# A change to a kernel

A Trainium2 kernel in raw Bass. Each change is traced through the code before it is run; then its result is given, and at the end why.

## The inputs

From the reference program:

~~~python
D_MODEL = 1024
BATCH = 1
SEQ = 512
DEPTH = 2
CHUNK = 64
N_A_LAYERS = max(1, DEPTH // 2)
N_B_LAYERS = DEPTH - N_A_LAYERS
CONV_WIDTH = 3
N_HEADS = 16
HEAD_DIM = D_MODEL // N_HEADS
Q_BLOCK = 128
PEER_HEADS = 8
PEER_N_KEYS = 128
PEER_N_EXPERTS = PEER_N_KEYS ** 2
PEER_D_KEY = 256
PEER_HALF = PEER_D_KEY // 2
PEER_TOPK = 16
PEER_TOKEN_BLOCK = 128
RMS_EPS = 1e-6
kernel_name = "yoco_shortconv_fox_peer_adaln"
_drawn_inputs = setup_inputs
def setup_inputs(seed: int = 0) -> dict:
    key = jax.random.key(seed)
    ks = jax.random.split(key, 23)
    d = D_MODEL
    nrm = jax.random.normal
    inv = d ** -0.5
    return {
        "x": nrm(ks[0], (BATCH, SEQ, d), jnp.float32),
        "c": nrm(ks[1], (BATCH, d), jnp.float32),
        "mix_norm": 1.0 + 0.05 * nrm(ks[2], (DEPTH, d), jnp.float32),
        "mix_ada_w": 0.2 * inv * nrm(ks[3], (DEPTH, d, 3 * d), jnp.float32),
        "mix_ada_b": 0.02 * nrm(ks[4], (DEPTH, 3 * d), jnp.float32),
        "ffn_norm": 1.0 + 0.05 * nrm(ks[5], (DEPTH, d), jnp.float32),
        "ffn_ada_w": 0.2 * inv * nrm(ks[6], (DEPTH, d, 3 * d), jnp.float32),
        "ffn_ada_b": 0.02 * nrm(ks[7], (DEPTH, 3 * d), jnp.float32),
        "a_w_in": inv * nrm(ks[8], (N_A_LAYERS, d, 3 * d), jnp.float32),
        "a_conv": (CONV_WIDTH ** -0.5) * nrm(ks[9], (N_A_LAYERS, CONV_WIDTH, d), jnp.float32),
        "a_w_out": inv * nrm(ks[10], (N_A_LAYERS, d, d), jnp.float32),
        "kv_norm": 1.0 + 0.05 * nrm(ks[11], (d,), jnp.float32),
        "kv_ada_w": 0.2 * inv * nrm(ks[12], (d, 2 * d), jnp.float32),
        "kv_ada_b": 0.02 * nrm(ks[13], (2 * d,), jnp.float32),
        "kv_w": inv * nrm(ks[14], (d, 2 * d + N_HEADS), jnp.float32),
        "f_bias": jax.random.uniform(ks[15], (N_HEADS,), jnp.float32, 2.0, 7.0),
        "b_w_q": inv * nrm(ks[16], (N_B_LAYERS, d, d), jnp.float32),
        "b_w_o": inv * nrm(ks[17], (N_B_LAYERS, d, d), jnp.float32),
        "peer_w_q": inv * nrm(ks[18], (DEPTH, d, PEER_HEADS * PEER_D_KEY), jnp.float32),
        "peer_sub_keys": (PEER_HALF ** -0.5) * nrm(ks[19], (DEPTH, PEER_HEADS, 2, PEER_N_KEYS, PEER_HALF), jnp.float32),
        "peer_u": inv * nrm(ks[20], (DEPTH, PEER_N_EXPERTS, d), jnp.float32),
        "peer_v": (PEER_HEADS ** -0.5) * nrm(ks[21], (DEPTH, PEER_N_EXPERTS, d), jnp.float32),
        "final_norm": 1.0 + 0.05 * nrm(ks[22], (d,), jnp.float32),
    }
def setup_inputs(seed=0):
    import zlib
    import numpy as np
    out = dict(_drawn_inputs(seed))
    spreads = {}
    factors = {'kv_norm': 3.706, 'kv_ada_b': 2.776}
    for name, (base, spread) in spreads.items():
        noise = np.random.default_rng([zlib.crc32(name.encode()), seed]).standard_normal(out[name].shape)
        drawn = base * np.exp(spread * noise) if base else spread * noise
        out[name] = __import__('jax').numpy.asarray(drawn.astype(out[name].dtype))
    for name, factor in factors.items():
        out[name] = (out[name] * factor).astype(out[name].dtype)
    return out
~~~

## The kernel

This version passes the check below. Parts that the changes do not touch are left out, as marked.

~~~python
from contextlib import ExitStack
import concourse.bass as bass
from concourse import mybir
ALU = mybir.AluOpType
ACT = mybir.ActivationFunctionType
F32 = mybir.dt.float32
U32 = mybir.dt.uint32
AX_X = mybir.AxisListType.X
P = 128
D = 1024
S = 512
NT = S // P
KB = D // P
HEADS = 16
HD = D // HEADS
# ... lines 16 to 21 left out
CW = 256
EPS = 1e-6
LOWEST = -3.0e38
FR = 112
N_ADA = (6 * D // CW, 8 * D // CW)
N_IN = 3 * D // CW
N_SQ = D // CW
# ... lines 29 to 35 left out
C_V = C_ADA1 + N_ADA[1]
C_KQ = C_V + N_SQ
# ... lines 38 to 43 left out
K_ID, K_MASK, K_IOTA, K_SEL, K_ONE = 0, 128, 256, 272, 288
K_COLS = 289
HALF = 4
BY_PE = 2
BY_DVE = HALF - BY_PE
STEPS = SLOTS // HALF
class Ticks:
    def __init__(self, eng, sem):
        self.eng, self.sem, self.n, self.turn, self.per, self.start = eng, sem, 0, None, 0, 0
# ... lines 53 to 55 left out
    def sync(self, back=0):
        n = self.n - back
        self.eng.wait_ge(self.sem, n if self.turn is None else self.turn * self.per + n)
    def enter(self, turn, per):
        self.turn, self.per, self.start = turn, per, self.n
    def leave(self, times):
        assert self.n - self.start == self.per, (self.n - self.start, self.per)
        self.n = self.start + self.per * times
        self.turn = None
def peeled(eng, times, body):
    body(0, True)
    if times > 1:
        with eng.Fori(1, times) as i:
            body(i, False)
def window(eng, turn, segments, ticks=None):
    at = 1
    for n, times, work, steps, *piece in segments:
        with eng.Fori(0, times) as k:
# ... lines 74 to 79 left out
        if ticks:
            ticks.leave(times)
        at += n * times
    assert at == STEPS // 2 - 1
def bass_trunk(nc, x, cT, consts, conv, f_w, f_bias, bias_rows, gains, keys, wstream, tables, out):
    with ExitStack() as ctx:
        def sb(name, shape, dt=F32):
            return ctx.enter_context(nc.sbuf_tensor(name, shape, dt))
        def sem(name):
            return ctx.enter_context(nc.semaphore(name))
        xs = sb("xs", [P, NT, D])
        hs = sb("hs", [P, NT, D])
        hT = sb("hT", [P, KB, S])
        rows = sb("rows", [P, 9, D])
        ring = sb("ring", [P, 16, D])
        wring = sb("wring", [P, 2, KB, CW])
        sc = sb("sc", [P, NT, LISTS, NK])
        kc = sb("kc", [P, K_COLS])
        cs = sb("cs", [P, 3, KB])
        sB = sb("sB", [P, KB, P])
        convs = sb("convs", [P, KB, 3])
# ... lines 101 to 113 left out
        diag = sb("diag", [P, 2, BY_PE, P])
        amax = sb("amax", [P, 2, NT])
        asum = sb("asum", [P, 2, NT])
        ainv = sb("ainv", [P, 2, NT])
        psum = ctx.enter_context(nc.psum_tensor("psum", [P, 8, 512], F32))
        ps = [psum[:, b, :] for b in range(8)]
        acc = psum[:, 6:8, :].rearrange("p a b -> p (a b)")
        acc_pe = psum[:, 4:6, :].rearrange("p a b -> p (a b)")
        ident = kc[:, K_ID:K_ID + P]
        mask = kc[:, K_MASK:K_MASK + P]
# ... lines 124 to 127 left out
        fw = ring[:, 13, 0:KB * FR].rearrange("p (k n) -> p k n", k=KB)
# ... lines 129 to 135 left out
        gT = hs[:].rearrange("p t n -> p (t n)").rearrange("p (k t) -> p k t", k=KB)
        hqT = ring[:, 0:4, :].rearrange("p a b -> p (a b)").rearrange("p (k t) -> p k t", k=KB)
        vs = ring[:, 4:8, :]
        kqs = ring[:, 11:13, :].rearrange("p a (b t) -> p a b t", b=2)
        scf = sc[:].rearrange("p a b c -> p (a b c)")
        cum = scf[0:FR, 0:512]
        aux_r = scf[0:FR, 512:1024]
# ... lines 143 to 148 stand in the diff
            def __init__(self, mem):
                def cut(a, b, **dims):
                    return mem[:, a:b].rearrange("p (l k) -> p l k", **dims) if dims else mem[:, a:b]
                self.cand = mem[:, 0:1024].rearrange("p (h a b) -> p h a b", h=4, a=TOPK)
                self.candf = cut(0, 1024, l=4)
                self.pick1, self.pick2 = cut(1024, 2048, k=TOPK), cut(0, 1024, k=TOPK)
                self.eq = cut(1024, 2048)
# ... lines 156 to 162 left out
        in_hT = Scratch(hT[:].rearrange("p a b -> p (a b)"))
# ... lines 164 to 168 left out
        w_used = [sem(f"w_used{s}") for s in range(2)]
# ... lines 170 to 180 left out
        n_tr = {n: sem(f"tr_{n}") for n in NORMS + ["att"]}
        n_hT = {n: sem(f"hT_{n}") for n in NORMS + ["att"]}
        c_out, cu_ok, g_ok = sem("c_out"), sem("cu_ok"), sem("g_ok")
        y_in = [sem(f"y_in{i}") for i in range(2)]
        q_mm = [sem(f"q_mm{i}") for i in range(2)]
        q_out = [sem(f"q_out{i}") for i in range(2)]
        s_done = [sem(f"s_done{i}") for i in range(2)]
# ... lines 188 to 193 stand in the diff
        r_d, r_e, r_ok = sem("r_d"), sem("r_e"), sem("r_ok")
        u_got = [sem(f"u_got{n}") for n in range(2)]
        v_got = [sem(f"v_got{n}") for n in range(2)]
        u_used = [sem(f"u_used{n}") for n in range(2)]
        v_used = [sem(f"v_used{n}") for n in range(2)]
        v_used_pe = [sem(f"v_used_pe{n}") for n in range(2)]
# ... lines 200 to 205 left out
        def w_ready(eng, n, i=0):
            eng.wait_ge(w_got[n % 2], 16 * (n // 2 + 1) + 16 * i)
        def w_done(eng, n, i=0):
            eng.wait_ge(w_used[n % 2], n // 2 + 1 + i)
        @block.sync
        def _(sp):
            def chunks(i, first):
                for s in range(2):
                    if not first:
                        sp.wait_ge(w_used[s], i)
                    sp.dma_start(wring[:, s].rearrange("p k n -> p (k n)"),
                                 wstream[2 * i + s]).then_inc(w_got[s], 16)
            peeled(sp, N_CHUNKS // 2, chunks)
# ... lines 219 to 222 left out
        def _(pe):
            def ada_pair(which, pair, i=0):
                for s in range(2):
                    w_ready(pe, (C_ADA0, C_ADA1)[which] + 2 * pair + s, i)
                    if pair:
                        pe.wait_ge(ada_out[which], 2 * i + (2 * pair - 1 + s))
                    for k in range(KB):
                        mm = pe.matmul(ps[s][:, 0:CW], sB[:, k, :], wring[:, s, k, :],
                                       start=(k == 0), stop=(k == KB - 1))
                    mm.then_inc(w_used[s], 1)
            def transposes(name, src, ready, tiles=range(NT)):
                for t in tiles:
                    ready(t)
                    for half in range(2):
# ... lines 237 to 239 left out
                        for j in range(4):
                            k = 4 * half + j
                            mm = pe.transpose(ps[b][:, j * P:(j + 1) * P], src[:, t, k * P:(k + 1) * P], ident)
                        mm.then_inc(n_tr[name], 1)
            def norm_T(name, tiles=range(NT)):
                transposes(name, hs, lambda t: pe.wait_ge(n_h[name], t + 1), tiles)
            def in_proj():
                pe.wait_ge(n_hT["mix0"], 2 * NT)
                pe.wait_ge(ada_out[0], N_ADA[0])
                def body(i, first):
                    for jp in range(2):
                        for third in range(3):
                            n = C_IN + 3 * jp + third
                            w_ready(pe, n, 3 * i)
                            if not (first and jp == 0):
                                s_free = (c_out, cu_ok, g_ok)[third]
                                pe.wait_ge(s_free, 4 * i + 2 * jp)
                            for jj in range(2):
                                for k in range(KB):
                                    mm = pe.matmul(ps[2 * third + jj], wring[:, n % 2, k, jj * P:(jj + 1) * P],
                                                   hT[:, k, :], start=(k == 0), stop=(k == KB - 1))
                            mm.then_inc(w_used[n % 2], 1)
                peeled(pe, 2, body)
            def project(src, c0, free):
                def body(i, first):
                    for s in range(2):
                        w_ready(pe, c0 + s, i)
                        for t in range(NT):
                            if not first:
                                pe.wait_ge(free, 4 * (2 * i + s - 2) + t + 1)
                            for k in range(KB):
                                mm = pe.matmul(ps[4 * s + t][:, 0:CW], src[:, k, t * P:(t + 1) * P],
                                               wring[:, s, k, :], start=(k == 0), stop=(k == KB - 1))
                        mm.then_inc(w_used[s], 1)
                peeled(pe, N_SQ // 2, body)
            def score_piece(L, rest, i, c, old=True, new=True, fresh=False):
                j, n = (4 * i + c) + LISTS * rest, S - P if rest else P
                qs = qs_rest if rest else qs_first
                if new:
                    if not (fresh and c < 2):
                        pe.wait_ge(q_out[L], j - 1)
                    w_ready(pe, C_PQ[L] + N_PQ * rest + c // 2, i)
                    for k in range(KB):
                        mm = pe.matmul(ps[c % 2][:, 0:n], wring[:, c // 2, k, c % 2 * P:(c % 2 + 1) * P],
                                       hT[:, k, rest * P:rest * P + n], start=(k == 0), stop=(k == KB - 1))
                    mm.then_inc(w_used[c // 2] if c % 2 else q_mm[L], 1)
                if old:
# ... lines 287 to 289 left out
                    for t in range(n // P):
                        mm = pe.matmul(ps[2 + c % 2][:, t * P:(t + 1) * P], qs[:, c % 2, t * P:(t + 1) * P],
                                       keyT[:, bass.ds((4 * i + c - 2) * NK, NK)], start=True, stop=True)
                    mm.then_inc(s_done[L], 1)
            def first_scores(L):
# ... lines 295 to 298 left out
                with pe.Fori(1, LISTS // 4) as i:
                    for c in range(4):
                        score_piece(L, 0, i, c)
                for c in range(2):
                    score_piece(L, 0, LISTS // 4, c, new=False)
            def rest_scores(L):
                return [(2, 1, None, 0, lambda k, c: score_piece(L, 1, k, c, old=c >= 2)),
                        (2, 3, None, 0, lambda k, c: score_piece(L, 1, k + 1, c)),
                        (1, 1, None, 0, lambda k, c: score_piece(L, 1, LISTS // 4, c, new=False)),
                        (1, 5, None, 0)]
            def forget():
                pe.wait_ge(n_hT["kv"], 2 * NT)
                pe.wait_ge(ld["fw"], 16)
                pe.wait_ge(ada_out[1], N_ADA[1])
                for k in range(KB):
                    mm = pe.matmul(ps[0][0:FR, :], fw[:, k, :], hT[:, k, :], start=(k == 0), stop=(k == KB - 1))
                mm.then_inc(f_done, 1)
# ... lines 316 to 378 stand in the diff
                    pe.wait_ge(v_got[n], 16 * HALF * (f + 1))
                    pe.wait_ge(diag_ok[n], BY_PE * (f + 1))
                    for j in range(BY_PE):
                        for c in range(2):
                            mm = pe.matmul(ps[4 + c], diag[:, n, j, :],
                                           ring[:, 8 + HALF * n + BY_DVE + j, c * 512:(c + 1) * 512],
                                           start=start and j == 0, stop=stop and j == BY_PE - 1,
                                           skip_group_check=True)
                    mm.then_inc(v_used_pe[n], 1)
                def turn(i, piece):
                    half(0, i + base)
                    if piece:
                        piece(0)
                    half(1, i + base)
# ... lines 393 to 396 left out
                half(0, base, start=True)
                half(1, base)
                window(pe, turn, segments)
                end = base + STEPS // 2 - 1
# ... lines 401 to 404 left out
            with pe.Fori(0, N_ADA[0] // 2 - 1) as i:
# ... lines 406 to 409 left out
            pe.wait_ge(g_ok, KB)
# ... lines 411 to 426 left out
            project(hT, C_V, v_out)
            norm_T("mix1")
            attention()
            pe.wait_ge(a_o, HEADS)
            transposes("att", hs, lambda t: None)
            pe.wait_ge(n_hT["att"], 2 * NT)
            project(hT, C_WO, y_in[1])
# ... lines 434 to 442 left out
        def _(act):
# ... lines 444 to 447 left out
            def ada_pair(which, c0, row0, i):
                for s in range(2):
                    w_done(act, c0 + s, i)
                    act.activation(flat_rows[:, bass.ds(row0 * D + (2 * i + s) * CW, CW)], ps[s][:, 0:CW],
                                   ACT.Copy).then_inc(ada_out[which], 1)
            def ada0(c0, n, row0):
                with act.Fori(0, n // 2) as i:
                    ada_pair(0, c0, row0, i)
            def copies(name, dst, tiles=range(NT)):
                for t in tiles:
                    for half in range(2):
                        b = 4 + 2 * (t % 2) + half
                        act.wait_ge(n_tr[name], 2 * t + half + 1)
                        act.activation(dst[:, 4 * half:4 * half + 4, t * P:(t + 1) * P],
                                       ps[b].rearrange("p (j t) -> p j t", j=4), ACT.Copy).then_inc(n_hT[name], 1)
            def norm(name, dst, x_sem, x_count, tiles=range(NT)):
                act.wait_ge(x_sem, x_count)
                for t in range(NT):
                    act.activation(hs[:, t, :], xs[:, t, :], ACT.Square,
                                   accum_out=stat[:, 0, t:t + 1]).then_inc(n_sq[name], 1)
# ... lines 468 to 471 left out
            def in_proj():
                def body(i, first):
                    for jp in range(2):
                        n = C_IN + 3 * jp
                        w_done(act, n, 3 * i)
                        if not (first and jp == 0):
                            act.wait_ge(cu_ok, 4 * i + 2 * jp)
                        for jj in range(2):
                            act.activation(c_s[:, jj, :], ps[jj], ACT.Copy).then_inc(c_out, 1)
                peeled(act, 2, body)
            def score_piece(L, rest, i, c, q=True, s=True, fresh=False):
                j, n = (4 * i + c) + LISTS * rest, S - P if rest else P
                qs = qs_rest if rest else qs_first
                if q:
                    b = (c - 1) % 2
                    if b:
                        w_done(act, C_PQ[L] + N_PQ * rest + (c - 2) // 2, i)
# ... lines 489 to 492 left out
                    act.activation(qs[:, b, 0:n], ps[b][:, 0:n], ACT.Copy).then_inc(q_out[L], 1)
                if s:
                    act.wait_ge(s_done[L], j - 2)
                    act.activation(sc[:, rest:rest + n // P, 4 * i + c - 3, :],
                                   ps[2 + (c - 3) % 2][:, 0:n].rearrange("p (t k) -> p t k", k=P),
                                   ACT.Copy).then_inc(s_out[L], 1)
            def first_scores(L):
                for c in range(4):
                    score_piece(L, 0, 0, c, q=c >= 1, s=c >= 3, fresh=True)
                with act.Fori(1, LISTS // 4) as i:
# ... lines 503 to 511 left out
            def soft(T):
                act.wait_ge(r_d, T + 1)
                act.activation(bd, bd, ACT.Exp).then_inc(r_e, 1)
            def gelus(T, segments, last=None):
                base = T * (STEPS // 2)
# ... lines 517 to 519 left out
                def spread(n, f, new=False):
                    act.wait_ge(coef_ok[n], f + 1)
                    if not new:
                        act.wait_ge(v_used_pe[n], f)
                    for j in range(BY_PE):
                        act.activation(diag[:, n, j, :], ident, ACT.Copy,
                                       scale=coef[:, n, BY_DVE + j:BY_DVE + j + 1]).then_inc(diag_ok[n], 1)
                def turn(i, piece, new=False):
                    spread(0, i + base, new)
                    half(1, i + base)
                    if piece:
                        piece(0)
                    spread(1, i + base, new)
                    half(0, i + (base + 1))
                    if piece:
                        piece(1)
                half(0, base)
                turn(0, None, T == 0)
                window(act, turn, segments)
                if last:
                    last()
                end = base + STEPS // 2 - 1
# ... lines 542 to 544 left out
            def forget():
                act.wait_ge(f_z, 1)
                me(act.activation(aux_r, cum, ACT.Abs))
                me.sync()
                me(act.activation(aux_b, aux_r, ACT.Exp, scale=-1.0))
                me.sync()
                act.activation(aux_r, aux_b, ACT.Ln, bias=one[0:FR, :]).then_inc(f_l, 1)
            def project_v():
                def body(i, first):
                    for s in range(2):
                        w_done(act, C_V + s, i)
                        for t in range(NT):
                            act.activation(vs[:, t, bass.ds((2 * i + s) * CW, CW)], ps[4 * s + t][:, 0:CW],
# ... lines 558 to 600 stand in the diff
            load(brow[:, 0:6, :], bias_rows[0:1, 0:6 * D].to_broadcast([P, 6 * D]).rearrange("p (r n) -> p r n", r=6), "bias0")
            load(gain[:, 0:2, :], gains[0:1, 0:2 * D].to_broadcast([P, 2 * D]).rearrange("p (r n) -> p r n", r=2), "gain0")
            load(convs[:], conv, "conv")
            load(keyT, keys[0], "keys0")
            load(fb[:], f_bias, "fb")
            act.wait_ge(ld["c"], 16)
            act.activation(cs[:, 1, :], cs[:, 0, :], ACT.Exp, scale=-1.0).then_inc(silu_e, 1)
# ... lines 608 to 610 left out
            norm("mix0", hT, ld["x"], 16)
            in_proj()
            norm("ffn0", hT, x_mix[0], 4 * N_SQ, [0])
            first_scores(0)
            copies("ffn0", hT, [1, 2, 3])
# ... lines 616 to 623 left out
            load(brow, bias_rows[0:1, 6 * D:14 * D].to_broadcast([P, 8 * D]).rearrange("p (r n) -> p r n", r=8), "bias1")
            load(gain, gains[0:1, 2 * D:5 * D].to_broadcast([P, 3 * D]).rearrange("p (r n) -> p r n", r=3), "gain1")
            load(fw, f_w, "fw")
            norm("kv", hT, x_ffn[0], NT)
# ... lines 628 to 631 left out
            norm("mix1", hqT, x_ffn[0], NT)
            attention()
            copies("att", hT)
            norm("ffn1", hT, x_mix[1], 4 * N_SQ, [0])
            first_scores(1)
            copies("ffn1", hT, [1, 2, 3])
# ... lines 638 to 640 left out
            load(rows[:, SHIFT, :], gains[0:1, 5 * D:6 * D].to_broadcast([P, D]), "gainf")
# ... lines 642 to 646 left out
        def _(dve):
            me = Ticks(dve, dv)
            def silu():
                dve.wait_ge(silu_e, 1)
                me(dve.tensor_scalar(cs[:, 2, :], cs[:, 1, :], 1.0, None, ALU.add))
                me.sync()
                me(dve.reciprocal(cs[:, 1, :], cs[:, 2, :]))
                me.sync()
                me(dve.tensor_tensor(cs[:, 2, :], cs[:, 0, :], cs[:, 1, :], ALU.mult))
                me.sync()
                dve.tensor_copy(sB[:], cs[:, 2, :].unsqueeze(2).to_broadcast([P, KB, P])).then_inc(silu_b, 1)
            def finish_rows(plan):
                for row, b, const, _ in plan:
                    me(dve.scalar_tensor_tensor(rows[:, row, :], rows[:, row, :], const, brow[:, b, :], ALU.add, ALU.add))
                me.sync()
                for row, _, _, g in plan:
                    if g is not None:
                        me(dve.tensor_tensor(rows[:, row, :], rows[:, row, :], gain[:, g, :], ALU.mult))
                me.sync()
            def norm(name, a_row, b_row):
                dve.wait_ge(n_sq[name], NT)
                dve.tensor_scalar(stat[:, 0, :], stat[:, 0, :], 1.0 / D, EPS, ALU.mult, ALU.add).then_inc(n_ms[name], 1)
                dve.wait_ge(n_rt[name], 1)
                me(dve.reciprocal(stat[:, 0, :], stat[:, 1, :]))
                me.sync()
                if name == "fin":
                    dve.wait_ge(ld["gainf"], 16)
                    for t in range(NT):
                        dve.scalar_tensor_tensor(xs[:, t, :], xs[:, t, :], stat[:, 0, t:t + 1], rows[:, SHIFT, :],
                                                 ALU.mult, ALU.mult).then_inc(y_ok, 1)
                    return
                for t in range(NT):
                    me(dve.scalar_tensor_tensor(hs[:, t, :], xs[:, t, :], stat[:, 0, t:t + 1], rows[:, a_row, :],
                                                ALU.mult, ALU.mult))
                    if t:
                        me.sync(1)
                        dve.tensor_tensor(hs[:, t - 1, :], hs[:, t - 1, :], rows[:, b_row, :], ALU.add).then_inc(n_h[name], 1)
                me.sync()
                dve.tensor_tensor(hs[:, NT - 1, :], hs[:, NT - 1, :], rows[:, b_row, :], ALU.add).then_inc(n_h[name], 1)
            def in_proj():
                me(dve.memset(cu[:, :, 0:2], 0.0))
                me.sync()
                def body(i, first):
                    for jp in range(2):
                        J = 4 * i + 2 * jp
                        n = C_IN + 3 * jp
                        me(dve.tensor_copy(taps[:], convs[:, bass.ds(J, 2), :]))
                        w_done(dve, n + 1, 3 * i)
                        for jj in range(2):
                            dve.wait_ge(c_out, J + jj + 1)
                            dve.tensor_tensor(cu[:, jj, 2:2 + S], ps[2 + jj], c_s[:, jj, :], ALU.mult).then_inc(cu_ok, 1)
                        dve.wait_ge(cu_ok, J + 2)
                        me.sync()
                        for jj in range(2):
                            me(dve.tensor_scalar(z_s[:, jj, :], cu[:, jj, 0:S], taps[:, jj, 0:1], None, ALU.mult))
                        for w in (1, 2):
                            for jj in range(2):
                                me.sync(1)
                                me(dve.scalar_tensor_tensor(z_s[:, jj, :], cu[:, jj, w:w + S], taps[:, jj, w:w + 1],
                                                            z_s[:, jj, :], ALU.mult, ALU.add))
                        w_done(dve, n + 2, 3 * i)
                        me.sync()
                        for jj in range(2):
                            dve.tensor_tensor(gT[:, bass.ds(J + jj, 1), :].squeeze(1), ps[4 + jj], z_s[:, jj, :],
                                              ALU.mult).then_inc(g_ok, 1)
                body(0, True)
                body(1, False)
            def add_projection(L, c0, gate_row):
                def body(i, first):
                    for s in range(2):
                        w_done(dve, c0 + s, i)
                        cols = bass.ds((2 * i + s) * CW, CW)
                        done = 2 * NT * i + NT * s
                        if not first:
                            dve.wait_ge(x_mix[L], done - NT)
                        for t in range(NT):
                            dve.tensor_tensor(y_s[:, s, t, :], ps[4 * s + t][:, 0:CW], rows[:, gate_row, cols],
                                              ALU.mult).then_inc(y_in[L], 1)
                        for t in range(NT):
                            dve.wait_ge(y_in[L], done + t + 1)
                            dve.tensor_tensor(xs[:, t, cols], xs[:, t, cols], y_s[:, s, t, :], ALU.add).then_inc(x_mix[L], 1)
# ... lines 728 to 740 left out
            def route_heads(T, i):
# ... lines 742 to 745 left out
                hh = bass.ds(4 * i, 4)
# ... lines 747 to 766 left out
            def route_gates(T):
                dve.tensor_tensor(bd, bs, bs[:, :, 0:1].to_broadcast([P, PH, TOPK]), ALU.subtract).then_inc(r_d, 1)
# ... lines 769 to 773 left out
                dve.tensor_tensor(gates[:, T % 2, :].rearrange("p (h k) -> p h k", h=PH), bd,
                                  gsum[:, 1, :].unsqueeze(2).to_broadcast([P, PH, TOPK]), ALU.mult).then_inc(r_ok, 1)
# ... lines 776 to 807 left out
            def experts(T, segments, last=None):
                t, base = T % NT, T * (STEPS // 2)
# ... lines 810 to 814 left out
                for b in (6, 7):
                    me(dve.memset(ps[b], 0.0))
                me.sync()
                def dot(n, r):
                    buf = ring[:, HALF * n + r, :]
                    dve.tensor_tensor_reduce(buf, buf, tok, 1.0, 0.0, ALU.mult, ALU.add,
                                             dots[:, n, r:r + 1]).then_inc(u_used[n], 1)
                def weigh(n, f, slot):
                    dve.wait_ge(act_ok[n], f + 1)
                    dve.tensor_tensor(coef[:, n, :], acts[:, n, :], g[:, bass.ds(slot, HALF)],
                                      ALU.mult).then_inc(coef_ok[n], 1)
                def add(n, f, r, first):
                    if r:
                        dve.wait_ge(v_used[n], BY_DVE * f + r)
                    elif not first:
                        dve.wait_ge(v_used[1 - n], BY_DVE * (f + n))
                    dve.scalar_tensor_tensor(acc, ring[:, 8 + HALF * n + r, :], coef[:, n, r:r + 1], acc,
                                             ALU.mult, ALU.add).then_inc(v_used[n], 1)
                def step(nu, fu, nv, fv, slot, first=False):
                    dve.wait_ge(u_got[nu], 16 * HALF * (fu + 1))
                    dot(nu, 0)
                    weigh(nv, fv, slot)
                    dot(nu, 1)
                    dve.wait_ge(v_got[nv], 16 * HALF * (fv + 1))
                    dve.wait_ge(coef_ok[nv], fv + 1)
                    add(nv, fv, 0, first)
                    dot(nu, 2)
                    add(nv, fv, 1, first)
                    dot(nu, 3)
                dve.wait_ge(u_got[0], 16 * HALF * (base + 1))
                for r in range(HALF):
                    dot(0, r)
                step(1, base, 0, base, 0, first=True)
                step(0, base + 1, 1, base, HALF)
                def turn(i, _):
                    step(1, i + base, 0, i + base, 2 * HALF * i)
                    step(0, i + (base + 1), 1, i + base, 2 * HALF * i + HALF)
                window(dve, turn, segments, me)
                if last:
                    last()
                end = base + STEPS // 2 - 1
                step(1, end, 0, end, SLOTS - 2 * HALF)
# ... lines 857 to 859 left out
                for r in range(BY_DVE):
                    add(1, end, r, False)
                dve.wait_ge(v_used[1], BY_DVE * (end + 1))
                me(dve.tensor_tensor(eq, acc, rows[:, F_GATE[T // NT], :], ALU.mult))
                me.sync()
                me(dve.tensor_tensor(xs[:, t, :], xs[:, t, :], eq, ALU.add))
                me.sync()
                dve.wait_ge(v_used_pe[1], end + 1)
                me(dve.tensor_tensor(eq, acc_pe, rows[:, F_GATE[T // NT], :], ALU.mult))
                me.sync()
                dve.tensor_tensor(xs[:, t, :], xs[:, t, :], eq, ALU.add).then_inc(x_ffn[T // NT], 1)
                dve.wait_ge(x_ffn[T // NT], t + 1)
            def forget():
                me(dve.memset(aux_l, 1.0))
                dve.wait_ge(f_done, 1)
                dve.wait_ge(ld["fb"], 16)
                dve.tensor_scalar(cum, ps[0][0:FR, :], fb[:], None, ALU.add).then_inc(f_z, 1)
                dve.wait_ge(f_l, 1)
                dve.wait_ge(f_z, 1)
                me(dve.scalar_tensor_tensor(aux_b, cum, 0.0, aux_r, ALU.min, ALU.subtract))
                me.sync()
                me(dve.tensor_tensor_scan(cum, aux_l, aux_b, 0.0, ALU.mult, ALU.add))
                me.sync()
                me(dve.tensor_copy(aux_r, cum))
                me(dve.tensor_copy(aux_b, cum))
                me.sync()
                for n in (0, 64):
                    me(dve.memset(aux_b[n:n + 32, :], -1.0))
# ... lines 888 to 939 stand in the diff
            dve.wait_ge(ld["gain0"], 16)
            dve.wait_ge(ada_out[0], 12)
            finish_rows([(SHIFT, 0, 0.0, None), (SCALE, 1, 1.0, 0), (GATE, 2, 1.0, None)])
            dve.wait_ge(ld["x"], 16)
            norm("mix0", SCALE, SHIFT)
            dve.wait_ge(ada_out[0], N_ADA[0])
# ... lines 946 to 973 left out
        def _(pool):
# ... lines 975 to 992 left out
            def tile(T):
                base = T * (STEPS // 2)
                new = T == 0
                pool.wait_ge(r_ok, T + 1)
                gather("u", T, 0, base, 0, new)
                gather("u", T, 1, base, HALF, new)
                gather("v", T, 0, base, 0, new)
                gather("u", T, 0, base + 1, 2 * HALF)
                gather("v", T, 1, base, HALF, new)
                with pool.Fori(1, STEPS // 2 - 1) as i:
                    gather("u", T, 1, i + base, 2 * HALF * i + HALF)
                    gather("v", T, 0, i + base, 2 * HALF * i)
                    gather("u", T, 0, i + (base + 1), 2 * HALF * i + 2 * HALF)
                    gather("v", T, 1, i + base, 2 * HALF * i + HALF)
                last = base + STEPS // 2 - 1
                gather("u", T, 1, last, SLOTS - HALF)
                gather("v", T, 0, last, SLOTS - 2 * HALF)
                gather("v", T, 1, last, SLOTS - HALF)
# ... lines 1011 to 1056 left out
~~~

## The check

Each version is built for the chip and then run in the instruction-level simulator with its race detector on. The run must end, and the outputs must be finite and agree with the reference within bounds. A version can fail by a data race, a semaphore race, a deadlock, NaN or inf, wrong values, a read of memory that it has not written, or a refusal by the build. The simulator fills memory that was never written with NaN and refuses most reads of bytes that still belong to an earlier tile.

## Change 1, to the kernel above

~~~diff
--- before.py
+++ after.py
@@ -143,6 +143,10 @@
         aux_b = scf[0:FR, 1024:1536]
         aux_l = scf[0:FR, 1536:2048]
         T_OFF = [0, 128, 384, 768]
+        UNITS = [(0, 1), (2,), (3,)]
+        U_COL = [0, P, 0, 0]
+        UPTO = [u[-1] + 1 for u in UNITS]
+        NU = len(UNITS)
         prob = scf[:, 2560:5120].rearrange("p (a b) -> p a b", a=2)
         probT = scf[:, 5120:6400]
         class Scratch:
@@ -188,6 +192,7 @@
         s_out = [sem(f"s_out{i}") for i in range(2)]
         f_done, f_z, f_l = sem("f_done"), sem("f_z"), sem("f_l")
         v_out = sem("v_out")
+        k_mm = sem("k_mm")
         k_out = sem("k_out")
         aux_ok, a_s, a_max, a_exp = sem("aux_ok"), sem("a_s"), sem("a_max"), sem("a_exp")
         a_tr, a_trc, a_pv, a_o = sem("a_tr"), sem("a_trc"), sem("a_pv"), sem("a_o")
@@ -316,63 +321,81 @@
             def attention():
                 pe.wait_ge(n_hT["mix1"], 2 * NT)
                 pe.wait_ge(v_out, 4 * N_SQ)
-                def kq(i, s, first):
-                    w_ready(pe, C_KQ + s, i)
-                    if not (first and s == 0):
-                        pe.wait_ge(a_o, 4 * i + 2 * s - 1)
-                    for k in range(KB):
-                        pe.matmul(ps[0], wring[:, s, k, 0:P], hT[:, k, :], start=(k == 0), stop=(k == KB - 1))
-                    if not (first and s == 0):
-                        pe.wait_ge(a_o, 4 * i + 2 * s)
-                    for k in range(KB):
-                        mm = pe.matmul(ps[1], wring[:, s, k, P:2 * P], hqT[:, k, :],
+                parts = [range(0, 3), range(3, 6), range(6, KB)]
+                def kq_part(i, c, q, ks, new=False):
+                    s, j = c % 2, 2 * i + c
+                    if ks[0] == 0:
+                        if not (new and not q):
+                            pe.wait_ge(k_out, 2 * j + q)
+                        if not q:
+                            w_ready(pe, C_KQ + s, i + c // 2)
+                    for k in ks:
+                        mm = pe.matmul(ps[0], wring[:, s, k, q * P:(q + 1) * P], (hT, hqT)[q][:, k, :],
                                        start=(k == 0), stop=(k == KB - 1))
-                    mm.then_inc(w_used[s], 1)
-                def scores(i, h, first):
-                    s, hh = h // 2, h % 2
-                    pb = 64 * hh
-                    if hh == 0:
-                        pe.wait_ge(k_out, 4 * i + 2 * s + 2)
-                    pe.wait_ge(aux_ok, 4 * i + h + 1)
-                    for t in range(NT):
-                        if not (first and h == 0):
-                            pe.wait_ge(a_exp, 4 * (4 * i + h - 1) + t + 1)
-                        ke = (t + 1) * P
-                        pe.matmul(ps[2 + t][:, 0:ke], kqs[pb:pb + 64, s, 1, t * P:ke], kqs[pb:pb + 64, s, 0, 0:ke],
+                    if ks[-1] == KB - 1:
+                        mm.then_inc(w_used[s] if q else k_mm, 1)
+                def scores(i, c, u, new):
+                    n, s, pb = 4 * i + c, c // 2, 64 * (c % 2)
+                    if u == 0:
+                        if c % 2 == 0:
+                            pe.wait_ge(k_out, n + 2)
+                        pe.wait_ge(aux_ok, n + 1)
+                    if not new:
+                        pe.wait_ge(a_exp, 4 * n - 4 + UPTO[u])
+                    for t in UNITS[u]:
+                        ke, o = (t + 1) * P, U_COL[t]
+                        pe.matmul(ps[2 + u][:, o:o + ke], kqs[pb:pb + 64, s, 1, t * P:ke], kqs[pb:pb + 64, s, 0, 0:ke],
                                   start=True, stop=False)
-                        pe.matmul(ps[2 + t][:, 0:ke], aux_l[pb:pb + 48, t * P:ke], aux_r[pb:pb + 48, 0:ke],
-                                  start=False, stop=True).then_inc(a_s, 1)
-                def values(i, h, first):
-                    n = 4 * i + h
-                    for t in range(NT):
-                        pe.wait_ge(a_exp, 4 * n + t + 1)
-                        if not (first and h == 0 and t < 2):
-                            pe.wait_ge(a_trc, 4 * n + t - 1)
+                        mm = pe.matmul(ps[2 + u][:, o:o + ke], aux_l[pb:pb + 48, t * P:ke], aux_r[pb:pb + 48, 0:ke],
+                                       start=False, stop=True)
+                    mm.then_inc(a_s, 1)
+                def turn_probs(i, c, u, new):
+                    n, m = 4 * i + c, NU * c + u
+                    pe.wait_ge(a_exp, 4 * n + UPTO[u])
+                    if not (new and m < 2):
+                        pe.wait_ge(a_trc, NU * 4 * i + m - 1)
+                    base = T_OFF[UNITS[u][0]]
+                    for t in UNITS[u]:
                         for kb in range(t + 1):
-                            mm = pe.transpose(ps[6 + t % 2][:, kb * P:(kb + 1) * P],
-                                              prob[:, h % 2, T_OFF[t] + kb * P:T_OFF[t] + (kb + 1) * P], ident)
-                        mm.then_inc(a_tr, 1)
-                    if not (first and h < 2):
+                            o = T_OFF[t] + kb * P
+                            mm = pe.transpose(ps[6 + m % 2][:, o - base:o - base + P], prob[:, c % 2, o:o + P], ident)
+                    mm.then_inc(a_tr, 1)
+                def values(i, c, u, new):
+                    n, m = 4 * i + c, NU * c + u
+                    pe.wait_ge(a_trc, NU * 4 * i + m + 1)
+                    if u == 0 and not (new and c < 2):
                         pe.wait_ge(a_o, n - 1)
-                    for t in range(NT):
-                        pe.wait_ge(a_trc, 4 * n + t + 1)
+                    for t in UNITS[u]:
                         for kb in range(t + 1):
-                            mm = pe.matmul(ps[h % 2][:, t * HD:(t + 1) * HD],
-                                           probT[:, T_OFF[t] + kb * P:T_OFF[t] + (kb + 1) * P],
+                            o = T_OFF[t] + kb * P
+                            mm = pe.matmul(ps[(1, 5)[c % 2]][:, t * HD:(t + 1) * HD], probT[:, o:o + P],
                                            vs[:, kb, bass.ds(n * HD, HD)], start=(kb == 0), stop=(kb == t))
                     mm.then_inc(a_pv, 1)
-                def body(i, first):
-                    for h in range(4):
-                        if h % 2 == 0:
-                            if not (first and h == 0):
-                                values(i, h - 1, first) if h else values(i - 1, 3, False)
-                            kq(i, h // 2, first)
-                            scores(i, h, first)
-                        else:
-                            scores(i, h, first)
-                            values(i, h - 1, first)
-                peeled(pe, HEADS // 4, body)
-                values(HEADS // 4 - 1, 3, False)
+                def step(i, c, u, new=False, last=False, only_values=False):
+                    if not (new and c == 0):
+                        turn_probs(i, c - 1, u, new and c == 1)
+                    if u:
+                        if not (new and c == 0):
+                            values(i, c - 1, u - 1, new)
+                    elif not (new and c < 2):
+                        values(i, c - 2, NU - 1, new)
+                    if not only_values:
+                        scores(i, c, u, new and c == 0)
+                        if not (last and c >= 2):
+                            kq_part(i, c // 2 + 1, c % 2, parts[u])
+                def body(i, new=False, last=False):
+                    for c in range(4):
+                        for u in range(NU):
+                            step(i, c, u, new, last)
+                kq_part(0, 0, 0, range(KB), True)
+                kq_part(0, 0, 1, range(KB), True)
+                body(0, new=True)
+                with pe.Fori(1, HEADS // 4 - 1) as i:
+                    body(i)
+                body(HEADS // 4 - 1, last=True)
+                for u in range(NU):
+                    step(HEADS // 4, 0, u, only_values=True)
+                values(HEADS // 4, -1, NU - 1, False)
             def add_rows(T, segments):
                 base = T * (STEPS // 2)
                 def half(n, f, start=False, stop=False):
@@ -558,43 +581,52 @@
                                            ACT.Copy).then_inc(v_out, 1)
                 peeled(act, N_SQ // 2, body)
             def attention():
-                def kq(i, s, first):
-                    w_done(act, C_KQ + s, i)
-                    if not first:
-                        act.wait_ge(a_s, 16 * i + 8 * s - 8)
-                    act.activation(kqs[:, s, 0, :], ps[0], ACT.Copy).then_inc(k_out, 1)
-                    act.activation(kqs[:, s, 1, :], ps[1], ACT.Copy, scale=HD ** -0.5).then_inc(k_out, 1)
-                def exps(i, h, first):
-                    n = 4 * i + h
-                    if not (first and h < 2):
-                        act.wait_ge(a_tr, 4 * (n - 1))
-                    for t in range(NT):
-                        ke = (t + 1) * P
+                def k_copy(i, c, new=False):
+                    j = 2 * i + c
+                    act.wait_ge(k_mm, j + 1)
+                    if not new:
+                        act.wait_ge(a_s, 2 * NU * j - 2 * NU)
+                    act.activation(kqs[:, c % 2, 0, :], ps[0], ACT.Copy).then_inc(k_out, 1)
+                def q_copy(i, c):
+                    w_done(act, C_KQ + c % 2, i + c // 2)
+                    act.activation(kqs[:, c % 2, 1, :], ps[0], ACT.Copy, scale=HD ** -0.5).then_inc(k_out, 1)
+                def exps(i, c, u, new):
+                    n = 4 * i + c
+                    if not (new and c < 2):
+                        act.wait_ge(a_tr, NU * n + (u + 1 - 2 * NU))
+                    for t in UNITS[u]:
+                        ke, o = (t + 1) * P, U_COL[t]
                         act.wait_ge(a_max, 4 * n + t + 1)
-                        act.activation(prob[:, h % 2, T_OFF[t]:T_OFF[t] + ke], ps[2 + t][:, 0:ke], ACT.Exp,
-                                       bias=amax[:, h % 2, t:t + 1],
-                                       accum_out=asum[:, h % 2, t:t + 1]).then_inc(a_exp, 1)
-                def probs_T(i, h, first):
-                    n = 4 * i + h
-                    if not (first and h == 0):
-                        act.wait_ge(a_pv, n)
-                    for t in range(NT):
-                        ke = (t + 1) * P
-                        act.wait_ge(a_tr, 4 * n + t + 1)
-                        act.activation(probT[:, T_OFF[t]:T_OFF[t] + ke], ps[6 + t % 2][:, 0:ke],
-                                       ACT.Copy).then_inc(a_trc, 1)
-                def body(i, first):
-                    for h in range(4):
-                        if h % 2 == 0:
-                            if not (first and h == 0):
-                                probs_T(i, h - 1, first) if h else probs_T(i - 1, 3, False)
-                            kq(i, h // 2, first)
-                            exps(i, h, first)
-                        else:
-                            exps(i, h, first)
-                            probs_T(i, h - 1, first)
-                peeled(act, HEADS // 4, body)
-                probs_T(HEADS // 4 - 1, 3, False)
+                        act.activation(prob[:, c % 2, T_OFF[t]:T_OFF[t] + ke], ps[2 + u][:, o:o + ke], ACT.Exp,
+                                       bias=amax[:, c % 2, t:t + 1],
+                                       accum_out=asum[:, c % 2, t:t + 1]).then_inc(a_exp, 1)
+                def probs_T(i, c, u, new):
+                    m = NU * c + u
+                    if not new:
+                        act.wait_ge(a_pv, NU * 4 * i + (m - NU + 1))
+                    act.wait_ge(a_tr, NU * 4 * i + m + 1)
+                    lo, hi = T_OFF[UNITS[u][0]], T_OFF[UNITS[u][-1]] + UPTO[u] * P
+                    act.activation(probT[:, lo:hi], ps[6 + m % 2][:, 0:hi - lo], ACT.Copy).then_inc(a_trc, 1)
+                def body(i, new=False, last=False):
+                    for c in range(4):
+                        for u in range(NU):
+                            if u == 0:
+                                if c % 2:
+                                    if not (last and c == 3):
+                                        k_copy(i, c // 2 + 1, new and c == 1)
+                                elif not (new and c == 0):
+                                    q_copy(i, c // 2)
+                            exps(i, c, u, new)
+                            if not (new and c == 0):
+                                probs_T(i, c - 1, u, new and c == 1)
+                k_copy(0, 0, True)
+                q_copy(0, 0)
+                body(0, new=True)
+                with act.Fori(1, HEADS // 4 - 1) as i:
+                    body(i)
+                body(HEADS // 4 - 1, last=True)
+                for u in range(NU):
+                    probs_T(HEADS // 4, -1, u, False)
             load(cs[:, 0, :], cT, "c")
             load(kc[:], consts, "const")
             load(xs[:], x.rearrange("(t p) d -> p t d", p=P), "x")
@@ -888,52 +920,54 @@
                     me(dve.memset(aux_r[n + 32:n + 48, :], 1.0))
                 me.sync()
             def attention():
-                def scores(i, h, first):
-                    n = 4 * i + h
-                    for t in range(NT):
-                        dve.wait_ge(a_s, 4 * n + t + 1)
-                        diag = ps[2 + t][:, t * P:(t + 1) * P]
-                        me(dve.tensor_tensor(diag, diag, mask, ALU.add))
-                        if t:
-                            me.sync(1)
-                            row_max(h, t - 1)
+                def scores(i, c, u):
+                    n = 4 * i + c
+                    dve.wait_ge(a_s, NU * n + u + 1)
+                    for t in UNITS[u]:
+                        diagonal = ps[2 + u][:, U_COL[t] + t * P:U_COL[t] + (t + 1) * P]
+                        me(dve.tensor_tensor(diagonal, diagonal, mask, ALU.add))
                     me.sync()
-                    row_max(h, NT - 1)
-                def row_max(h, t):
-                    dve.reduce_max(amax[:, h % 2, t:t + 1], ps[2 + t][:, 0:(t + 1) * P], AX_X,
-                                   negate=True).then_inc(a_max, 1)
-                def aux(i, h, first):
-                    n = 4 * i + h
-                    rows48 = slice(64 * (h % 2), 64 * (h % 2) + 48)
-                    if not (first and h < 2):
-                        dve.wait_ge(a_s, 4 * (n - 1))
+                    for t in UNITS[u]:
+                        dve.reduce_max(amax[:, c % 2, t:t + 1], ps[2 + u][:, U_COL[t]:U_COL[t] + (t + 1) * P], AX_X,
+                                       negate=True).then_inc(a_max, 1)
+                def aux(i, c, new=False):
+                    n = 4 * i + c
+                    rows48 = slice(64 * (c % 2), 64 * (c % 2) + 48)
+                    if not (new and c < 2):
+                        dve.wait_ge(a_s, NU * n - NU)
                     dve.tensor_tensor(aux_l[rows48, :], aux_b[rows48, :],
                                       kc[rows48, bass.ds(K_SEL + n, 1)].to_broadcast([48, S]), ALU.mult).then_inc(aux_ok, 1)
-                def finish(i, h):
-                    n = 4 * i + h
-                    dve.wait_ge(a_exp, 4 * n + 4)
-                    me(dve.reciprocal(ainv[:, h % 2, :], asum[:, h % 2, :]))
-                    dve.wait_ge(a_pv, n + 1)
-                    me.sync()
+                def inverse(i, c):
+                    dve.wait_ge(a_exp, 4 * (4 * i + c) + 4)
+                    me(dve.reciprocal(ainv[:, c % 2, :], asum[:, c % 2, :]))
+                def finish(i, c):
+                    n = 4 * i + c
+                    dve.wait_ge(a_pv, NU * n + NU)
                     dve.tensor_tensor(hs[:, :, bass.ds(n * HD, HD)],
-                                      ps[h % 2][:, 0:NT * HD].rearrange("p (t d) -> p t d", t=NT),
-                                      ainv[:, h % 2, :].unsqueeze(2).to_broadcast([P, NT, HD]), ALU.mult).then_inc(a_o, 1)
-                def body(i, first):
-                    for h in range(4):
-                        aux(i, h, first)
-                        if h % 2 == 0:
-                            if not (first and h == 0):
-                                finish(i, h - 1) if h else finish(i - 1, 3)
-                            scores(i, h, first)
-                        else:
-                            scores(i, h, first)
-                            finish(i, h - 1)
-                body(0, True)
-                with dve.Fori(1, HEADS // 4) as i:
+                                      ps[(1, 5)[c % 2]][:, 0:NT * HD].rearrange("p (t d) -> p t d", t=NT),
+                                      ainv[:, c % 2, :].unsqueeze(2).to_broadcast([P, NT, HD]), ALU.mult).then_inc(a_o, 1)
+                def body(i, new=False, last=False):
+                    for c in range(4):
+                        scores(i, c, 0)
+                        if not (new and c == 0):
+                            inverse(i, c - 1)
+                        scores(i, c, 1)
+                        if not (new and c < 2):
+                            finish(i, c - 2)
+                        if not (last and c == 3):
+                            aux(i, c + 1, new)
+                        scores(i, c, 2)
+                aux(0, 0, True)
+                body(0, new=True)
+                with dve.Fori(1, HEADS // 4 - 1) as i:
                     me.enter(i - 1, 20)
-                    body(i, False)
-                me.leave(HEADS // 4 - 1)
-                finish(HEADS // 4 - 1, 3)
+                    body(i)
+                me.leave(HEADS // 4 - 2)
+                body(HEADS // 4 - 1, last=True)
+                inverse(HEADS // 4, -1)
+                finish(HEADS // 4, -2)
+                me.sync()
+                finish(HEADS // 4, -1)
             dve.wait_ge(ld["c"], 16)
             silu()
             dve.wait_ge(ld["bias0"], 16)
~~~

### Trace

1. Hunks in order.
- Constants: `UNITS = [(0, 1), (2,), (3,)]`, `U_COL = [0, P, 0, 0]`, `UPTO = [2, 3, 4]`, `NU = 3`.
- New semaphore `k_mm`.
- PE `attention`: K and Q both go to `ps[0]` in three parts. Scores go to `ps[2 + u]`, transposes to `ps[6 + m % 2]`, PV to `ps[1]` or `ps[5]`.
- ACT `attention`: `k_copy`, `q_copy`, and `exps` and `probs_T` per unit.
- DVE `attention`: scores per unit, `finish` split into `inverse` and `finish`, a loop over i = 1, 2 with `me.enter(i - 1, 20)`.

Notation: n is the head, and a step is (n, u). `a_s`, `a_tr`, `a_trc` and `a_pv` rise 3 per head; `a_max` and `a_exp` rise 4. Pair j = 2i + c holds heads 2j and 2j+1.

2. Shapes. Unit 0 takes columns 0:128 and 128:384 of `ps[2]`; unit 1 takes 384 columns, unit 2 takes 512. Transposes of unit 0 cover offsets 0..384, and `probs_T` copies `lo:hi` = 0:384, 384:768, 768:1280, which fills `probT` (1280). All of it fits a 512-column bank.

3. Two groups in `ps[2]`. The Trainium skill, PSUM — Partial Sum Buffer, says a start matmul clears the written-bits of the whole bank but not the data, and that matmuls complete in program order. The t = 0 group ends before the t = 1 start, so its data survives. The PV groups in `ps[1]`/`ps[5]` likewise run one after another per t. The parted K/Q group in `ps[0]` is interleaved only with matmuls to other banks; its bits stay set.

4. Ticks. Per head, `scores` ticks 2 + 1 + 1 and `inverse` ticks 1, giving 5; four heads give 20, matching `me.enter(i - 1, 20)`. `me.leave(HEADS // 4 - 2)` is 2 trips, as `Fori(1, 3)` runs.

5. K/Q chain. `kq_part` waits `k_out >= 2j + q`. K(1) at step (0,0) waits 2, met by `k_copy(0, 0, True)` and `q_copy(0, 0)`. Q(1) at (1,0) waits 3: ACT issues `k_copy(0, 1)` at its (1,0) after `k_mm >= 2`, which K(1) part 3 gives at PE (0,2). Scores of head 2 wait `k_out >= 4`: `q_copy(0, 1)` waits `w_done(C_KQ + 1, 0)`, raised by Q(1) part 3 at PE (1,2). For c = 2 the slot is `2 % 2 = 0` with offset `i + 1`, the same in `w_ready` and `w_done`. `k_copy` for j = 2 overwrites slot 0 after `a_s >= 6`, when heads 0 and 1 are scored; `q_copy` follows it. The last trip skips j = 8 on both engines, and j = 7 is copied at c = 1 and c = 2. Chunks used: 8.

6. Deadlock, first trips. PE (1,0): `turn_probs` of head 0 needs `a_exp >= 2`, from ACT (0,0). `scores(1,0)` needs `aux_ok >= 2`, from DVE head 0. PE (1,1): `values(0,0)` needs `a_trc >= 1`; ACT (1,0) runs `k_copy`, then `exps(1,0)` (`a_max >= 5`, from `a_s >= 4`, PE (1,0)), then `probs_T`. All needed PE work is earlier. In general PE (n,u) needs `a_trc >= 3(n-1) + u`, from ACT (n,u-1), which needs PE scores (n,u-1). `values(n-1, 0)` needs `a_o >= n - 2`, which is `finish(n-3)` in DVE head n-1, earlier. `finish(n-2)` needs `a_pv >= 3n - 3`, from PE (n,0). `probs_T` needs `a_pv >= m' - 2` for global index m', the same unit of the previous head, done in an earlier PE step. Tail: PE (16,u) needs `a_trc` 45..48, and ACT's last `probs_T(4, -1, u)` need `a_pv >= 43 + u`, `a_tr >= 46 + u`; `a_pv` reaches 45 at PE (16,0). No cycle appears.

7. Score banks. PE rewrites `ps[2 + u]` after `a_exp >= 4n - 4 + UPTO[u]`, the exps of head n-1, which followed `a_max`. Now the readers inside unit 0. DVE issues `reduce_max` for t = 0, then for t = 1, both on `ps[2]`, each `.then_inc(a_max, 1)`. ACT waits per t: `act.wait_ge(a_max, 4 * n + t + 1)`. For n = 0, t = 0 the wait is `a_max >= 1`. So the Exp reading `ps[2][:, 0:128]` may start while the second `reduce_max` reads `ps[2][:, 128:384]`. Is anything else ordering them? At n = 0 the ACT instruction before is `q_copy(0, 0)`, and the `a_tr` wait is skipped by `new and c < 2`. For later heads `a_tr >= 3n + u - 5` concerns head n-2. No wait asks for `a_max >= 4n + 2` before the t = 0 Exp. The mask adds, which are the writes, are finished by `me.sync()`, so both accesses are reads. The Trainium skill, PSUM — Partial Sum Buffer, states that a ScalarE read and a VectorE read on one bank × quadrant collide even on disjoint columns. Both span 128 partitions. Before the change each t had its own bank `ps[2 + t]`. This is an unordered same-bank pair on every head, first at head 0.

8. PV banks. `finish(n)` reads `ps[(1, 5)[c % 2]]` after `a_pv >= 3n + 3`; PE rewrites it for head n+2 after `a_o >= n + 1`. `-1 % 2 = 1` and `-2 % 2 = 0` keep the parity. First use of `ps[5]`: the earlier `copies("mix1")` and `project_v` readers end before `n_hT["mix1"] >= 8` and `v_out >= 16`, waited on at the top.

9. `ps[6]`/`ps[7]`. `turn_probs` at index m' waits `a_trc >= m' - 1`, so copy m'-2 of the same bank is done; 12 per trip keeps the parity. `prob` slot reuse waits `a_tr >= 3(n-2) + u + 1`, exact.

10. Small buffers. `asum` of head n is rewritten by `exps(n, 0)` after `a_max >= 4n + 1`; `inverse(n-2)` ran in DVE head n-1, and the `me.sync()` in `scores(n-1, 1)` covers it. `finish(n-2)` reads `ainv` written one head earlier, behind the same syncs; the final `finish` has its own `me.sync()`. `inverse(n)` overwrites `ainv[:, n % 2]` in head n+1, read by `finish(n-2)` in head n; that `finish` signals only `a_o`. Later `me.sync()` calls wait on later DVE instructions, and the same PSUM page gives the VectorE queue as strict FIFO, so this holds unless the detector wants a direct edge. `amax` rewrite for head n follows `a_s`, which follows `a_exp` of head n-1. `aux(n)` waits `a_s >= 3n - 3`, head n-2 scored; `aux(0, 2, new)` does wait.

11. Weighing. Counts, shapes and waits balance, with no deadlock or value fault found. The fault is step 7: the t = 0 Exp on ACT and the t = 1 `reduce_max` on DVE touch bank 2 with no order, from head 0 on. The remaining doubt is whether the detector flags a read against a read; the check lists PSUM bank conflicts as races. The forecast is a failure by a PSUM bank conflict.

Verdict before the run: it fails with a data race (chance of passing: 30 in 100).

### Result

The version failed with a data race.

~~~text
PsumBankConflict: PSUM bank conflict (core 0): Activation READ(psum) and the earlier DVE READ(psum) both use PSUM bank 2, partitions 0-31, and nothing orders them: the earlier instruction is DVE instruction #2219 and engine Activation is only synchronized with DVE instructions through #2218.
Prior Instruction I-7469 : DVE TensorReduce out=[dt.float32@amax_set+1:[[8, 128], [1, 1]]] in=[dt.float32@psum_set+1152:[[4096, 128], [1, 256]]] op=AluOpType.max axis=AxisListType.X negate=True  update:S[a_max]++1
Current Instruction I-4125 : ACT Activation wait:S[a_max]>=1 out=[dt.float32@sc_set+2560:[[8192, 128], [1, 128]], dt.float32@asum_set:[[8, 128], [1, 1]]] in=[dt.float32@psum_set+1024:[[4096, 128], [1, 128]], dt.float32@amax_set:[[8, 128], [1, 1]], 1, 0] func=ActivationFunctionType.Exp  update:S[a_exp]++1
~~~

## Trying a fix

Step 7 found this. I-7469 is DVE's `reduce_max` for t = 1, reading bank 2 at offset 1152; I-4125 is ACT's t = 0 Exp at offset 1024, waiting only `a_max>=1`. A repair can make every Exp wait for `4 * n + UPTO[u]`.

~~~diff
--- before.py
+++ after.py
@@ -597,5 +597,5 @@
                     for t in UNITS[u]:
                         ke, o = (t + 1) * P, U_COL[t]
-                        act.wait_ge(a_max, 4 * n + t + 1)
+                        act.wait_ge(a_max, 4 * n + UPTO[u])
                         act.activation(prob[:, c % 2, T_OFF[t]:T_OFF[t] + ke], ps[2 + u][:, o:o + ke], ACT.Exp,
                                        bias=amax[:, c % 2, t:t + 1],
~~~

For unit 0 the wait becomes `4 * n + 2`, so both maxima of bank 2 are complete before either Exp; units 1 and 2 keep `4 * n + 3` and `4 * n + 4`. Neither maximum depends on an Exp of the same unit, so no deadlock arises, and no increment changes. The remaining risk is a second fault hidden until now, in the reuse of `ps[0]`, `ps[5]` or `ainv`; the recounted waits cover all three. Chance of passing: 86 in 100.

The patched version passed the check.

The run confirms that the patched wait orders the two readers of bank 2 and that no second fault shows in the simulator; the patched version was not run on a chip. The patch cures the fault and gives up only the overlap of the t = 0 Exp with the t = 1 `reduce_max`. Only the t = 0 Exp lacked this count; the other Exps already waited for it. "the recounted waits cover all three" fails for `ainv`, which needs DVE queue order.

## Why change 1 failed

The rule comes from the Trainium skill, PSUM — Partial Sum Buffer: two engines on one bank × quadrant collide, read against read and on disjoint columns too. Before the change the same per-tile wait sufficed because each tile had its own bank `ps[2 + t]`. By that page a chip would raise `PSUM_COLLISION` and could return wrong reads if the two overlap in time (not run).

The trace in hindsight. Step 7 decided it, and it holds. One clause of step 11 is false: the printed check names data races and semaphore races, and does not list PSUM bank conflicts as races; only the result shows that the checker counts them so. The result settles step 11's doubt: the checker flags a read against a read in one bank. The patched version leaves the DVE code unchanged, so step 10's doubt over `ainv` between `finish(n-2)` and `inverse(n)` raised no objection in the simulator. Step 4's tick count rests on the left-out call method of `Ticks`. Step 10 rested `ainv` on queue order together with later `me.sync()` waits; those waits count later DVE instructions and not `finish(n-2)` itself, so the queue order is needed.

To carry over. When a change packs several tiles into one PSUM bank, check every per-tile wait between two engines: any two accesses by different engines to the same bank and quadrant need an order, reads and disjoint columns included. Either order will do, so an engine must wait for each access of the other engine to that bank and quadrant that is not itself ordered after its own.
